# A change to a kernel

A Trainium2 kernel in raw Bass. Each change is traced through the code before it is run; then its result is given, and at the end why.

## The inputs

From the reference program:

~~~python
D_MODEL = 1024
BATCH = 1
SEQ = 256
DEPTH = 2
GRID_W = 64
CTX_LEN = 256
MIX_WIDTH = D_MODEL
A_WIDTH = MIX_WIDTH // 2
B_WIDTH = MIX_WIDTH - A_WIDTH
SHORT_CONV_W = 3
CONFORMER_CONV_W = 31
AB_IN = 3 * A_WIDTH + 2 * B_WIDTH
C_HEAD_DIM = 64
C_V_DIM = 2 * C_HEAD_DIM
C_HEADS = (MIX_WIDTH // 2) // C_V_DIM
C_QK = C_HEADS * 2 * C_HEAD_DIM
C_V = C_HEADS * C_V_DIM
HY_WIDTH = MIX_WIDTH - C_V
CD_IN = 2 * C_QK + C_V + 3 * HY_WIDTH
Q_BLOCK = 128
ROPE_THETA = 10000.0
HY_BANDS = 16
HY_EMB = 2 * HY_BANDS + 1
HY_ORDER = 64
HY_MIN_DECAY = math.log(1e-2) / 1.5
HY_MAX_DECAY = math.log(1e-2) / 0.3
N_EXPERTS = 16
EXPERT_FF = 1024
EC_CAPACITY = 2
NORM_EPS = 1e-6
SUBLN_EPS = 1e-5
NA_HEADS = 8
NA_HEAD_DIM = 64
NA_WIN_ROWS = 8
NA_WIN_COLS = 16
NA_QCOL_BLOCK = NA_WIN_COLS
NA_KCOL_BLOCK = 2 * NA_WIN_COLS
SW_HEADS = 8
SW_KV_HEADS = 2
SW_HEAD_DIM = 64
SW_WINDOW = 128
SW_BLOCK = 128
REL_BUCKETS = 32
REL_MAX_DIST = 128
D_FF = 2816
N_BRANCHES = 2
EPS = 1e-6
NEG = -1e30
def setup_inputs(seed=0):
    out = dict(first_inputs(seed))
    for name, value in second_inputs(seed + 1).items():
        if name != "x":
            out[name + "_2"] = value
    return out
def setup_inputs(seed=0):
    import zlib
    import numpy as np
    out = dict(_drawn_inputs(seed))
    spreads = {}
    factors = {'conv_b_bias': 7.278,
     'ln_b_g': 2.731,
     'ln_b_b': 8.0,
     'g_q': 4.969,
     'g_k': 5.701,
     'lam_q2': 8.0,
     'lam_k2': 6.277,
     'g_subln': 3.351,
     'hf_b1': 3.569,
     'hf_freq': 4.902,
     'hf_b2': 2.731,
     'mix_norm_2': 3.719,
     'b_gate_2': 8.0,
     'na_q_norm_2': 8.0,
     'na_k_norm_2': 8.0,
     'na_rpb_2': 4.141,
     'sw_q_norm_2': 8.0,
     'sw_k_norm_2': 8.0,
     'sw_sink_2': 8.0,
     't5_rel_table_2': 8.0}
    for name, (base, spread) in spreads.items():
        noise = np.random.default_rng([zlib.crc32(name.encode()), seed]).standard_normal(out[name].shape)
        drawn = base * np.exp(spread * noise) if base else spread * noise
        out[name] = jnp.asarray(drawn.astype(out[name].dtype))
    for name, factor in factors.items():
        out[name] = (out[name] * factor).astype(out[name].dtype)
    return out
~~~

## The kernel

This version passes the check below. Parts that the changes do not touch are left out, as marked.

~~~python
import math
from contextlib import contextmanager
import numpy as np
import concourse.bass as bass
from concourse import mybir
F32 = mybir.dt.float32
ACT = mybir.ActivationFunctionType
ALU = mybir.AluOpType
AX = mybir.AxisListType
ET = mybir.EngineType
P = 128
D = 1024
KB = D // P
T = 256
NS = 2
TT = T // P
# ... lines 17 to 19 left out
NE, CAP = 16, 32
# ... lines 21 to 33 left out
SLOTS, SLOT = 12, 2048
# ... lines 35 to 47 left out
LVEC, NLVEC = columns(("ffn1_norm", KB), ("mix_norm", KB), ("ffn2_norm", KB), ("b_gate", 2 * KB),
                      ("na_q_norm", 1), ("na_k_norm", 1), ("sw_q_norm", 1), ("sw_k_norm", 1))
KEPT, NKEPT = columns(("ident", P), ("ones", P), ("halves", P), ("rope_swap", P), ("slot_no", CAP))
# ... lines 51 to 71 left out
def pack_layer_vectors(a):
    lots = []
    for l in range(LAYERS):
        col = {n: blocks(a[n + "_2"][l]) for n in ("ffn1_norm", "mix_norm", "ffn2_norm", "b_gate")}
        col |= {n: twice(a[n + "_2"][l]) for n in ("na_q_norm", "na_k_norm", "sw_q_norm", "sw_k_norm")}
# ... lines 77 to 81 left out
def kept_constants():
    halves = np.kron(np.eye(2), np.ones((DH, DH)))
# ... lines 84 to 87 left out
    return np.concatenate([np.eye(P), np.ones((P, P)), halves, swap, slot_no], axis=1).astype(np.float32)
# ... lines 89 to 123 left out
class Count:
# ... lines 125 to 127 left out
    def step(self, ins, steps=1):
        ins.then_inc(self.sem, self.unit * steps)
        self.n += steps
        return self.here()
# ... lines 132 to 142 left out
class Queue:
# ... lines 144 to 149 left out
    def after(self, *marks, turn=None):
        for m in marks:
            if m is None:
                continue
            if isinstance(m, (list, tuple)):
                self.after(*m, turn=turn)
                continue
            if m.loop is None:
                v = m.value()
                if v == 0:
                    continue
                if self.past.get(m.count, 0) >= v or (m.count in self.past_turn):
                    continue
                self.past[m.count] = v
            elif turn is not None:
                v = m.value(turn)
            elif m.loop is self.loop:
                if self.past_turn.get(m.count, 0) >= m.n:
                    continue
                self.past_turn[m.count] = m.n
                v = m.value(self.turn)
            else:
                v = m.value(m.loop.turns - 1)
                if self.past.get(m.count, 0) >= v:
                    continue
                self.past[m.count] = v
            self.eng.wait_ge(m.count.sem, v)
    def done(self, ins):
        return self.count.step(ins)
    def last(self):
        return [c.here() for c in self.counts]
# ... lines 181 to 198 left out
def program(nc, a, out, known):
# ... lines 200 to 207 left out
    U = hold("normed", NS * KB * T)[:, :].rearrange("p (s k t) -> p s k t", s=NS, k=KB)
# ... lines 209 to 217 left out
    MAIN, SUB = 0, 1
    arena = hold("arena", ARENA)
    banks = [nc.alloc_psum_tensor(f"bank{b}", [P, 512], F32) for b in range(8)]
    bank_read = [None] * 8
# ... lines 222 to 227 left out
    ident, ones, halves = kept("ident"), kept("ones"), kept("halves")
    class Carve:
        def __init__(self, at=0, end=ARENA, mem=None):
            self.at, self.end, self.mem = at, end, arena[:, :] if mem is None else mem
        def __call__(self, *shape):
            n = math.prod(shape)
            self.at += n
            assert self.at <= self.end, (self.at, self.end)
            part = self.mem[:, self.at - n:self.at]
            if len(shape) == 1:
                return part
            names = "abcd"[:len(shape)]
            return part.rearrange(f"p ({' '.join(names)}) -> p {' '.join(names)}", **dict(zip(names, shape)))
    landed = [Count(nc, f"landed{s}", 16) for s in range(SLOTS)]
    chunks_read = Count(nc, "chunks_read")
    pe.counts.append(chunks_read)
    issued = [0]
    def fetch(src):
        slot, k = issued[0] % SLOTS, src.shape[0] // P
        issued[0] += 1
        if issued[0] > SLOTS:
            sp.after(Mark(chunks_read, issued[0] - SLOTS, chunks_read.loop))
        tile = ring[:, slot * SLOT:(slot + 1) * SLOT].rearrange("p (k n) -> p k n", k=k)
        return tile, landed[slot].step(nc.sync.dma_start(tile, src.rearrange("(k p) n -> p k n", p=P)))
    def meet():
        marks = [q.last() for q in (pe, act, dve)]
        for q in workers:
            q.after(marks)
    def mm(o, lhsT, rhs, start, stop):
        return nc.tensor.matmul(o, lhsT, rhs, start=start, stop=stop, skip_group_check=True)
# ... lines 258 to 260 left out
    def A(o, x, func, *marks, bias=None, scale=None, accum=None):
        act.after(*marks)
        kw = {}
        if bias is not None:
            kw["bias"] = bias
        if scale is not None:
            kw["scale"] = scale
        if accum is not None:
            kw["accum_out"] = accum
        return act.done(nc.scalar.activation(o, x, func, **kw))
# ... lines 271 to 273 left out
    def copy_v(o, x, *marks):
        dve.after(*marks)
        return dve.done(nc.vector.tensor_copy(o, x))
# ... lines 277 to 283 left out
        return dve.done(nc.vector.scalar_tensor_tensor(out=o, in0=x, scalar=s, in1=y, op0=op0, op1=op1))
# ... lines 285 to 289 left out
        return dve.done(nc.vector.tensor_reduce(o, x, AX.X, op, negate=negate))
# ... lines 291 to 296 left out
    def load(count, dst, src, q=act, after=()):
        q.after(*after)
        return count.step(q.eng.dma_start(dst, src))
# ... lines 300 to 303 left out
    carve = Carve(0, ARENA - NMIDDLE - 2048 - TT * 2 * T)
# ... lines 305 to 307 left out
    top = Carve(carve.end)
# ... lines 309 to 314 left out
    fill(eps_columns[:, MAIN:MAIN + 1], EPS)
    m_eps = fill(eps_columns[:, SUB:SUB + 1], SUB_EPS)
    m = fill(cond, 0.0)
    A(cond[:, :, 0], vec("c", 0, KB), ACT.Silu, m, m_vec)
    m_cond = A(cond[:, :, 1], vec("c_ctx", 0, KB), ACT.Silu)
# ... lines 320 to 323 left out
    def ada_steps(l, pair):
        bank = banks[ADA_BANK]
        pe.after(m_cond)
        pe.after(bank_read[ADA_BANK])
        for h in range(2):
            c0 = D * (2 * pair + h)
            for r in range(KB // 2):
                w, there = fetch(a["w_ada"][l, 2 * P * r:2 * P * (r + 1), c0:c0 + D])
                pe.after(there)
                for kk in range(2):
                    k = 2 * r + kk
                    for half in range(2):
                        j = 2 * h + half
                        ins = mm(bank[32 * j:32 * j + 32, :], cond[:, k, :],
                                 w[:, kk, 512 * half:512 * half + 512], k == 0, k == KB - 1)
                m = chunks_read.step(ins)
# ... lines 340 to 345 left out
        turned = ada_turned.rearrange("p (c j s) -> p c j s", c=4, j=4)
        m = bank_read[TURN_BANK] = copy_a(turned, banks[TURN_BANK][:, :].rearrange("p (c j m) -> p c j m", c=4, j=4)[:, :, :, 0:NS],
                                          pe.done(ins), turned_read[0])
        yield
        for j in range(4):
            sec, k = 2 * pair + j // 2, 4 * (j % 2)
            bias = vec("b_ada", (l * 6 + sec) * KB + k, 4).rearrange("p (k o) -> p k o", o=1).broadcast_to([P, 4, NS])
            done = VV(MOD[:, l, sec, k:k + 4, :], turned[:, :, j, :], bias, ALU.add, marks=[m, m_vec])
        turned_read[0] = done
        yield done
    def fold(l, n, m):
        g = vec("g_ffn" if n else "g_mix", l * KB, KB)
        for s in range(NS):
            m = STT(FOLD[:, l, n, :, s], MOD[:, l, 3 * n + 1, :, s], 1.0, g, ALU.add, ALU.mult, marks=[m])
        return m
# ... lines 361 to 376 stand in the diff
            for i, s in enumerate(streams):
                v = STT(U[:, s, k, :], H[:, s, k, :], FOLD[:, l, n, k, s:s + 1], rinv[:, i * T:i * T + T],
                        ALU.mult, ALU.mult, marks=[m])
                v = A(U[:, s, k, :], U[:, s, k, :], ACT.Identity, v, bias=MOD[:, l, 3 * n, k, s:s + 1])
            out.append(v)
        return out
    def columns_of(w, c0, n=SLOT // KB):
        return w[:, c0:c0 + n]
    sq, rinv, mean = carve(1024), carve(512), carve(512)
    GI, SG, CA = carve(512), carve(512), carve(512)
    PA, PB = carve(NS, T + 2), carve(NS, T + TAPS_B - 1)
    Z = carve(JB, NS * T)
    Y = carve(KB, NS * T)
    act.after(m_x, m_ctx)
    dve.after(m_x, m_ctx)
    pe.after(m_kept)
    m_rms = rms(5, (0, 1), sq, rinv)
    fold(0, 0, ada(0, 0))
    u_ready = modulated(0, 0, (0, 1), rinv, [m_rms, dve.last()])
# ... lines 396 to 414 left out
    def sine(o, x, m):
# ... lines 416 to 421 left out
        return A(o, x, ACT.Sin, m)
    def long_filter():
        freq = vec("hf_freq")[0:64, :]
        m = m_filter
        for w, rows, x, bias in ((fw1, 33, z, "hf_b1"), (fw2, 64, hid, "hf_b2")):
            pe.after(m, bank_read[5])
            m = pe.done(mm(banks[5][0:64, 0:T], w[0:rows, 0:64], x[0:rows, :], True, True))
# ... lines 429 to 433 left out
        for t in range(TT):
            pe.after(bank_read[5 + t])
            m = pe.done(mm(banks[5 + t][:, :], hid[0:64, t * P:t * P + P], fw3[0:64, :], True, True))
# ... lines 437 to 439 left out
        for f in range(4):
            b = 5 + f % 2
            pe.after(bank_read[b])
            for t in range(TT):
                ins = mm(banks[b][:, :], dft[:, t, f * P:f * P + P], htok[:, t, :], t == 0, t == TT - 1)
# ... lines 445 to 450 left out
    w_in = a["w_in_ab"][0]
    GROUP = {"gate_out": 0, "gate_in": 1, "val": 2, "glu_a": 3, "glu_g": 4}
    both = lambda x: x.rearrange("p (s t) -> p s t", s=NS)
    def tap(name, k, j):
        return vec(name, k * JB + j)
    for jp in range(JB // 2):
        w = {g: fetch(columns_of(w_in, AW * GROUP[g] + 256 * jp)) for g in ("gate_in", "val", "glu_g", "glu_a", "gate_out")}
        for jj in range(2):
            j, got = 2 * jp + jj, {}
            for b, (g, (tile, there)) in enumerate(w.items()):
                pe.after(there)
                pe.after(bank_read[b])
                for k in range(KB):
                    pe.after(u_ready[k])
                    ins = mm(both(banks[b][:, :]), tile[:, k, P * jj:P * jj + P], U[:, :, k, :], k == 0, k == KB - 1)
                got[g] = (chunks_read if jj else pe.count).step(ins)
                if g == "gate_in":
                    m_gi = bank_read[b] = copy_a(GI, banks[b][:, :], got[g], dve.last())
                elif g == "val":
                    m_pa = bank_read[b] = VV(PA[:, :, 1:T + 1], both(banks[b][:, :]), both(GI), ALU.mult,
                                             marks=[got[g], m_gi, m_pads, dve.last()])
                elif g == "glu_g":
                    m_sg = bank_read[b] = A(SG, banks[b][:, :], ACT.Sigmoid, got[g], dve.last())
# ... lines 474 to 476 left out
            next(filter_steps)
# ... lines 478 to 488 left out
    beside = ada_steps(1, 1)
    next(beside)
    pe.after(m_z)
    pe.after(bank_read[0])
    for j in range(JB):
        ins = mm(banks[0][:, :], ones, Z[:, j, :], j == 0, j == JB - 1)
    m_mean = bank_read[0] = TS(mean, banks[0][:, :], 1.0 / AW, ALU.mult, marks=[pe.done(ins)])
    read = [None, None]
    pe.after(bank_read[1])
    for j in range(JB):
        m = VV(Z[:, j, :], Z[:, j, :], mean, ALU.subtract, marks=[m_mean])
        pe.after(A(sq[:, 512 * (j % 2):512 * (j % 2) + 512], Z[:, j, :], ACT.Square, m, read[j % 2]))
        read[j % 2] = pe.done(mm(banks[1][:, :], ones, sq[:, 512 * (j % 2):512 * (j % 2) + 512], j == 0, j == JB - 1))
    bank_read[1], m = inverse_rms(rinv, banks[1][:, :], 1.0 / AW, MAIN, read[1])
    next(beside)
    for j in range(JB):
        v = VV(Z[:, j, :], Z[:, j, :], rinv, ALU.mult, marks=[m])
        m_y = A(Y[:, JB + j, :], Z[:, j, :], ACT.Silu, v, bias=vec("ln_b_b", j), scale=vec("ln_b_g", j))
    next(beside)
    def project_back(w, rhs, l, streams, m):
        pe.after(m)
        for c in range(KB // 2):
            tile, there = fetch(columns_of(w, 256 * c))
            pe.after(there)
            for half in range(2):
                n, b = 2 * c + half, 2 + (2 * c + half) % 4
                pe.after(bank_read[b])
                w_ = len(streams) * T
                for k in range(KB):
                    ins = mm(banks[b][:, 0:w_], tile[:, k, P * half:P * half + P], rhs[:, k, :], k == 0, k == KB - 1)
                m = (chunks_read if half else pe.count).step(ins)
                for i, s in enumerate(streams):
                    bank_read[b] = STT(H[:, s, n, :], banks[b][:, i * T:i * T + T], MOD[:, l, 2, n, s:s + 1],
                                       H[:, s, n, :], ALU.mult, ALU.add, marks=[m])
# ... lines 523 to 529 stand in the diff
        weights = [a["w_gate"], a["w_up"], a["w_down"]]
        def chunk(g, e, which, r):
# ... lines 532 to 537 stand in the diff
        OH = carve(2 * S, NE * CAP)
        OHW = carve(2 * S, NE * CAP)
        SW = carve(NE // EG, S * T)
        SG, HH, HT = carve(512), carve(512), carve(4, 2 * CAP * 2)
        AF, POS, tmp = carve(TT, S * NE), carve(TT, S * NE), carve(TT * S, NE)
        W0, W1, mask, cum = carve(T), carve(T), carve(T), carve(T)
# ... lines 544 to 552 stand in the diff
            for i, s in enumerate(streams):
                c = (t * S + i) * NE
                for k in range(KB):
                    pe.after(u_ready[k])
                    ins = mm(banks[0][:, c:c + NE], U[:, s, k, P * t:P * t + P],
                             vec("w_router", (l * KB + k) * NE, NE), k == 0, k == KB - 1)
        m = pe.done(ins)
        for i, s in enumerate(streams):
            for t in range(TT):
                for half in range(2):
                    b = 1 + (2 * t + half) % 4
                    pe.after(bank_read[b])
                    for c in range(4):
                        ins = turn_over(banks[b][:, P * c:P * c + P], U[:, s, 4 * half + c, P * t:P * t + P])
                    m_turn = bank_read[b] = copy_a(U2T[:, 2 * i + t, 512 * half:512 * half + 512], banks[b][:, :],
                                                   pe.done(ins), u_ready[-1])
        for step in beside[0:1]:
            step()
        logits = banks[0][:, 0:TT * S * NE].rearrange("p (a e) -> p a e", e=NE)
        af = AF.rearrange("p t (s e) -> p (t s) e", e=NE)
        wide = lambda x: x.rearrange("p (a o) -> p a o", o=1).broadcast_to([P, TT * S, NE])
        m = RED(mx, logits, ALU.max, marks=[m])
        m = bank_read[0] = VV(tmp, logits, wide(mx), ALU.subtract, marks=[m])
        m = A(tmp, tmp, ACT.Exp, m)
        m = RED(sm, tmp, ALU.add, marks=[m])
        m = RECIP(sm, sm, m)
        m_af = VV(af, tmp, wide(sm), ALU.mult, marks=[m])
        R = S * NE
# ... lines 581 to 583 left out
        m = bank_read[5] = copy_v(W0[0:R, :], banks[5][0:R, 0:T], pe.done(ins))
        for step in beside[1:2]:
            step()
# ... lines 587 to 601 left out
        m = bank_read[6] = copy_v(POS.rearrange("p t r -> p (t r)"), banks[6][:, 0:TT * R], pe.done(ins))
        for step in beside[2:]:
            step()
        slot_no = kept("slot_no").rearrange("p (o j) -> p o j", o=1).broadcast_to([P, NE, CAP])
        for i in range(S):
# ... lines 607 to 611 left out
        for g in range(NE // EG):
            b = 1 + g
            pe.after(bank_read[b])
            for i in range(S):
                for t in range(TT):
                    ins = turn_over(banks[b][:, (2 * i + t) * P:(2 * i + t + 1) * P], OHW[:, 2 * i + t, P * g:P * g + P], m_ohw)
            bank_read[b] = copy_a(SW[:, g, :], banks[b][:, 0:S * T], pe.done(ins))
        GATE, UP, TURN, DOWN, OUT = 0, 1, 3, 4, 5
        XE = U[:, 0].rearrange("p k (e m) -> p k e m", e=EG)
        fill(XE, 0.0, m_turn)
        swf = SW.rearrange("p g n -> p (g n)")
        with turns_of(nc, f"experts{l}", NE // EG, [*workers, sp],
                      [*(q.count for q in workers), chunks_read, *landed], known, made) as (loop, g):
            meet()
            m_xe = []
            for q, b in enumerate((2, 5, 6, 7)):
                for k in (2 * q, 2 * q + 1):
                    for i in range(S):
                        c = S * P * (k % 2) + P * i
                        for t in range(TT):
                            ins = mm(banks[b][:, c:c + P], U2T[:, 2 * i + t, P * k:P * k + P],
                                     OH[:, 2 * i + t, bass.ds(g * P, P)], t == 0, t == TT - 1)
                m = pe.done(ins)
                for k in (2 * q, 2 * q + 1):
                    got = banks[b][:, S * P * (k % 2):S * P * (k % 2) + S * P].rearrange("p (i e j) -> p i e j", i=S, e=EG)
                    to = XE[:, k].rearrange("p e (i j) -> p i e j", i=NS)[:, 0:S]
                    m_xe.append((copy_v if q % 2 else copy_a)(to, got, m))
            read = {b: m_xe for b in range(8)}
            for e in range(EG):
                for which, b in ((0, GATE), (1, UP)):
                    if e > 0:
                        pe.after(read[b])
                    for r in range(KB // 2):
                        w = chunk(g, e, which, r)
                        for kk in range(2):
                            k = 2 * r + kk
                            pe.after(m_xe[k])
                            for half in range(2):
                                ins = mm(banks[b][64 * half:64 * half + 64, :], XE[:, k, e, :],
                                         w[:, kk, 512 * half:512 * half + 512], k == 0, k == KB - 1)
                        m = chunks_read.step(ins)
                    if which == 0:
                        m_sg = read[b] = A(SG, banks[b][:, :], ACT.Silu, m, dve.last())
# ... lines 655 to 659 left out
                m_ht = read[TURN] = copy_v(HT.rearrange("p a b -> p (a b)"), banks[TURN][:, :], pe.done(ins))
                pe.after(m_ht, read[DOWN])
                for r in range(KB // 2):
                    w = chunk(g, e, 2, r)
                    for kk in range(2):
                        k = 2 * r + kk
                        half, c = divmod(k, 4)
                        for out_half in range(2):
                            ins = mm(banks[DOWN][64 * out_half:64 * out_half + 64, :], HT[:, c, 64 * half:64 * half + 64],
                                     w[:, kk, 512 * out_half:512 * out_half + 512], k == 0, k == KB - 1)
                    m = chunks_read.step(ins)
                for i in range(S):
                    for out_half, copy in ((0, copy_a), (1, copy_v)):
# ... lines 673 to 675 left out
                read[DOWN] = (act.last(), dve.last())
            pe.after(act.last(), dve.last())
            for n in range(KB):
                b = OUT + n % 3
                if n >= 3:
                    pe.after(read[b])
                for i in range(S):
                    ins = mm(banks[b][:, T * i:T * i + T], YG[:, i, P * n:P * n + P],
                             swf[:, bass.ds(g * (S * T) + T * i, T)], True, True)
                m = pe.done(ins)
                for i, s in enumerate(streams):
                    read[b] = STT(H[:, s, n, :], banks[b][:, T * i:T * i + T], MOD[:, l, 5, n, s:s + 1], H[:, s, n, :],
                                  ALU.mult, ALU.add, marks=[m])
        issued[0] = chunks_read.n
# ... lines 690 to 696 stand in the diff
    V = carve(NS * TT, HEADS * P)
    at_var = carve.at
    var = carve(3072)
    reuse = Carve(at_var, at_var + 3072)
    Y, PT = reuse(KB, T), reuse(2 * TT, TT * P)
    PROD, GO = carve(JB, T), carve(JB, T)
    UT = carve(TT, AW)
    sq = carve(1024)
    rinv = carve(512)
    pad, gated = carve(2, T + 2), UT[:, 0, :]
    t1, t2 = sq[:, 0:512], sq[:, 512:1024]
    head_stats, lam, gq8, gsub = carve(2, 16), carve(4), carve(1), carve(1)
    u_ready = modulated(1, 0, (0, 1), rinv, rms(7, (0, 1), sq, rinv))
    ctx_u = U[:, 1].rearrange("p k t -> p (k t)")
    ctx_h = H[:, 1].rearrange("p k t -> p (k t)")
    exps = [x.rearrange("p (b n) -> p b n", b=4) for x in (ctx_u, U[:, 0].rearrange("p k t -> p (k t)"))]
    UF = ctx_h.rearrange("p (b n) -> p b n", b=4)
    w_in = a["w_in_cd"][0]
# ... lines 715 to 719 left out
    m = pe.done(mm(banks[6][:, 0:2], ones, lam[:, 0:2], True, True))
    m = bank_read[6] = A(lam[:, 2:4], banks[6][:, 0:2], ACT.Exp, m)
    m_lam = STT(lam[:, 0:1], lam[:, 2:3], LAM_INIT, lam[:, 3:4], ALU.add, ALU.subtract, marks=[m])
    def rope(x, b, tmp, m):
        pe.after(bank_read[b])
        pe.after(m)
        m = pe.done(mm(banks[b][:, 0:T], kept("rope_swap"), x, True, True))
        m = bank_read[b] = VV(tmp, banks[b][:, 0:T], SIN, ALU.mult, marks=[m, m_middle, dve.last()])
        m2 = VV(x, x, COS, ALU.mult, marks=[pe.last()])
        return VV(x, x, tmp, ALU.add, marks=[m, m2])
# ... lines 730 to 737 left out
    def norm_heads(x, h, b, n, at, gain, m):
        flat, inv, b2 = sq[:, 512 * (h % 2):512 * (h % 2) + n], var[:, at:at + n], 4 + h % 2
        m = bank_read[b] = A(flat, banks[b][:, 0:n], ACT.Square, m, pe.last())
        pe.after(bank_read[b2], m)
        m = pe.done(mm(banks[b2][:, 0:n], halves, flat, True, True))
        bank_read[b2], m = inverse_rms(inv, banks[b2][:, 0:n], 1.0 / DH, MAIN, m)
        m = STT(x, x, gain, inv, ALU.mult, ALU.mult, marks=[m, m_gq])
        to_rope.append(lambda: roped.append(rope(x[:, 0:T], 6 + h % 2, rinv[:, T * (h % 2):T * (h % 2) + T], m)))
    def project_heads(c0, dst, var_at, rhs, n, gain):
        for c in range(2):
            tile, there = fetch(columns_of(w_in, c0 + 256 * c))
            pe.after(there)
            for half in range(2):
                h = b = 2 * c + half
                pe.after(bank_read[b])
                for k in range(KB):
                    pe.after(u_ready[k])
                    ins = mm(banks[b][:, 0:n], tile[:, k, P * half:P * half + P], rhs(k), k == 0, k == KB - 1)
                m = (chunks_read if half else pe.count).step(ins)
# ... lines 757 to 760 left out
    project_heads(512, K, 1024, lambda k: U[:, :, k, :], 512, vec("g_k"))
    tiles = [fetch(columns_of(w_in, 1024 + 256 * c)) for c in range(2)]
    for s in range(NS):
        for t in range(TT):
            b = 6 + t
            pe.after(bank_read[b])
            for c, (tile, there) in enumerate(tiles):
                pe.after(there)
                for k in range(KB):
                    ins = mm(banks[b][:, 256 * c:256 * c + 256], U[:, s, k, P * t:P * t + P], tile[:, k, :],
                             k == 0, k == KB - 1)
            m_v = chunks_read.step(ins, 2) if (s, t) == (NS - 1, TT - 1) else pe.done(ins)
            m_vcopy = bank_read[b] = copy_v(V[:, 2 * s + t, :], banks[b][:, :], m_v)
            catch_up()
    project_heads(0, Q, 0, lambda k: U[:, 0, k, :], T, gq8)
    def short_conv(c):
        for n, (first, dst) in enumerate(((512, PROD), (1024, None), (0, GO))):
            tile, there = fetch(columns_of(w_in, 1536 + first + 256 * c))
# ... lines 779 to 781 left out
            for half in range(2):
                for k in range(KB):
                    ins = mm(banks[b][:, T * half:T * half + T], tile[:, k, P * half:P * half + P], U[:, 0, k, :],
                             k == 0, k == KB - 1)
            m = chunks_read.step(ins)
            m = bank_read[b] = copy_a(pad[:, :, 1:T + 1], banks[b][:, :].rearrange("p (c t) -> p c t", c=2), m, dve.last())
# ... lines 788 to 796 left out
    fill(pad, 0.0, act.last())
    m_pad = dve.last()
# ... lines 799 to 803 left out
    def scores(h, e_free):
# ... lines 805 to 807 left out
        for b in range(4):
            pe.after(bank_read[b])
            got.append(pe.done(mm(banks[b][:, :], Q[64 * (b % 2):64 * (b % 2) + 64, h, P * (b // 2):P * (b // 2) + P],
                                  K[64 * (b % 2):64 * (b % 2) + 64, h, :], True, True)))
        for b in range(4):
            m = RED(stat[:, b, 0:1], banks[b][:, :], ALU.max, marks=[got[b], e_free], negate=True)
            m = bank_read[b] = A(E[:, b, :], banks[b][:, :], ACT.Exp, m, bias=stat[:, b, 0:1], accum=stat[:, b, 1:2])
# ... lines 815 to 822 left out
    def values(h, m):
# ... lines 824 to 833 left out
        for kb in range(4):
            ins = mm(banks[5][:, 0:T], V[:, kb, P * h:P * h + P], PT[:, kb, :], kb == 0, kb == 3)
        got = pe.done(ins)
        m = A(Y[:, h, :], banks[5][:, 0:T], ACT.Square, got)
        pe.after(m)
        m = pe.done(mm(banks[5][:, T:2 * T], ones, Y[:, h, :], True, True))
        _, m = inverse_rms(Y[:, h, :], banks[5][:, T:2 * T], 1.0 / P, SUB, m)
        bank_read[5] = STT(Y[:, h, :], banks[5][:, 0:T], gsub, Y[:, h, :], ALU.mult, ALU.mult, marks=[m, m_gsub])
        return turned
    def spectrum(m):
# ... lines 844 to 850 left out
        for f in range(4):
            b = 6 + f % 2
            pe.after(bank_read[b])
            for t in range(TT):
                ins = mm(banks[b][:, :], dft[:, t, P * f:P * f + P], UT[:, t, :], t == 0, t == TT - 1)
            m = bank_read[b] = copy_v(UF[:, f, :], banks[b][:, :], pe.done(ins))
# ... lines 857 to 865 left out
    def back_in_time(m):
        pe.after(m, m_middle)
        for blk in range(JB):
            b = 6 + blk % 2
            pe.after(bank_read[b])
            for f in range(4):
                ins = mm(banks[b][:, 0:T], UF[:, f, P * blk:P * blk + P], idft[:, f, :], f == 0, f == 3)
# ... lines 873 to 876 left out
    p0 = scores(0, pe.last())
    m_prod = short_conv(1)
    p1 = scores(1, pe.last())
# ... lines 880 to 886 left out
    attention_done = [q.last() for q in (pe, act, dve)]
    values(3, p3)
    carve = Carve()
# ... lines 890 to 895 left out
    by_the_way = Carve(0, KB * T, ctx_u)
# ... lines 897 to 901 left out
            load(in_late, hot, a["late"][:, 1024:1536], pool),
            load(in_late, table[0:32, :], a["t5_rel_table_2"], pool)][-1]
    project_back(a["w_out_cd"][0], Y, 1, (0,), [m_hy, dve.last()])
    pe.after(bank_read[0])
    pe.after(late)
    m = pe.done(mm(banks[0][0:SW_H, :], table[0:32, :], hot[0:32, :], True, True))
    m = bank_read[0] = copy_a(dist[0:SW_H, :], banks[0][0:SW_H, :], m)
    scratch = nc.dram_tensor("distance_bias", (SW_H, 2 * T), F32, kind="Internal").ap()
    m = load(out_dist, scratch, dist[0:SW_H, :], pool, [m])
    for t in range(TT):
        pairs = bass.AP(tensor=scratch.tensor, offset=P - P * t, ap=[[1, P], [2 * T, SW_H], [1, T]])
        m_pairs = load(in_bias, SW_BIAS[:, :, t, :], pairs, pool, [m])
    for t in range(TT):
        pool.after(m_pairs)
# ... lines 916 to 922 stand in the diff
    OUT2 = U[:, 1]
    merged = H[:, 1]
    free_g = Carve(0, 2 * KB * T, GATES.rearrange("p n t -> p (n t)"))
    var, rinv = free_g(13, T), free_g(T)
    sg = [GATES.rearrange("p n t -> p (n t)")[:, 512 * n:512 * n + 512] for n in range(2)]
    heads = Carve(0, FB * T, HID.rearrange("p n t -> p (n t)"))
    QA, KA, QS, KS, KSX = heads(4, T), heads(4, T), heads(4, T), heads(T), heads(T)
    VA, VS = heads(TT, 512), heads(TT, P)
    sq = spare[:, 0:1024]
    SC = [spare[:, 512 * n:512 * n + 512].rearrange("p (t k) -> p t k", t=TT) for n in range(2)]
    PT = [spare[:, 1024 + 512 * n:1536 + 512 * n].rearrange("p (k q) -> p k q", k=TT) for n in range(2)]
    g8 = small[:, 0:2]
    stats = small[:, 16:16 + 16 * 8]
    in_bias_na = counted("in_na_bias")
    def now(name, i=0):
        c = LVEC[name][0] + i
        return cur[:, c:c + 1]
# ... lines 940 to 948 left out
        return x.rearrange("p (n q) -> p n q", q=P)[:, :, ::-1]
    with turns_of(nc, "layers", LAYERS, [*workers, sp],
                  [*(q.count for q in workers), chunks_read, *landed, in_bias_na], known, made) as (loop, l):
        meet()
        first = issued[0]
        read = {b: None for b in range(8)}
        def chunk(w, rows, cols):
            tile, there = fetch(w[l, rows, cols])
            pe.after(there)
            return tile
        def wide(w, c):
            return chunk(w, slice(0, D), slice(256 * c, 256 * c + 256))
        h_ready = [None] * KB
        m = copy_v(cur[:, :], lvec_mem[:, bass.ds(l * NLVEC, NLVEC)], m_layers)
# ... lines 963 to 976 stand in the diff
            pe.after(read[b])
            for half in range(halves_):
                for k in range(KB):
                    pe.after(ready[k])
# ... lines 981 to 989 stand in the diff
                m = project(wide(gate, c), b, ready)
                m_s = read[b] = A(sg[c % 2], banks[b][:, :], ACT.Silu, m, dve.last())
                m = project(wide(up, c), 2 + b, ready)
                m_h = read[2 + b] = VV(HID[:, 2 * c:2 * c + 2, :].rearrange("p n t -> p (n t)"), banks[2 + b][:, :],
                                       sg[c % 2], ALU.mult, marks=[m, m_s])
            pe.after(*(read[b] for b in range(4, 8)))
            for c in range(FB // 2):
                w = chunk(down, slice(256 * c, 256 * c + 256), slice(0, D))
                pe.after(m_h)
                for kk in range(2):
                    k = 2 * c + kk
                    for n in range(KB):
                        ins = mm(banks[4 + n // 2][:, T * (n % 2):T * (n % 2) + T], w[:, kk, P * n:P * n + P],
                                 HID[:, k, :], k == 0 and n % 2 == 0, k == FB - 1)
                m = chunks_read.step(ins, 1 + (idle if c == FB // 2 - 1 else 0))
            for p in range(KB // 2):
                h_ready[2 * p] = h_ready[2 * p + 1] = read[4 + p] = STT(h0[:, 2 * p:2 * p + 2, :], banks[4 + p][:, :].rearrange("p (n t) -> p n t", n=2), 0.5,
                                  h0[:, 2 * p:2 * p + 2, :], ALU.mult, ALU.add, marks=[m])
            return returned
        def na_bias():
            m_rpb = load_na_bias(l)
            for t in range(TT):
                pool.after(m_rpb, late)
                m = pool.done(nc.gpsimd.tensor_tensor(
# ... lines 1014 to 1022 stand in the diff
            to, got = sq[:, 512 * slot:512 * slot + w], banks[b][:, 0:w]
            if queries:
                to, got = reversed_queries(to), got.rearrange("p (n q) -> p n q", q=P)
            m = read[b] = A(to, got, ACT.Square, m, pe.last())
            pe.after(m, read[6])
            m = pe.done(mm(banks[6][:, 0:w], halves, sq[:, 512 * slot:512 * slot + w], True, True))
            inv = var[:, v:v + n, :].rearrange("p n t -> p (n t)")
            read[6], m = inverse_rms(inv, banks[6][:, 0:w], 1.0 / DH, MAIN, m)
            return STT(dst, dst, gain, inv, ALU.mult, ALU.mult, marks=[m, m_g8])
        flip = [0]
        def next_bank():
            flip[0] ^= 1
            return 4 + flip[0]
        w_in = a["w_in_2"]
        def heads_in(dst, v, first_chunk, gain, queries=False):
            nonlocal later
            for c in range(2):
                b = next_bank()
                m = project(wide(w_in, first_chunk + c), b, ready)
                if later:
                    later()
                to, got = dst[:, 2 * c:2 * c + 2, :].rearrange("p n t -> p (n t)"), banks[b][:, :]
                if queries:
                    to, got = reversed_queries(to), got.rearrange("p (n q) -> p n q", q=P)
                m = read[b] = copy_v(to, got, m)
                part = dst[:, 2 * c:2 * c + 2, :].rearrange("p n t -> p (n t)")
# ... lines 1049 to 1054 stand in the diff
            pe.after(read[b])
            for c in range(2):
                for k in range(KB):
# ... lines 1058 to 1081 stand in the diff
            if half == 0:
                gate_tile[0] = wide(w_in, 9 + c)
            b = next_bank()
            pe.after(read[b])
            for k in range(KB):
                ins = mm(banks[b][:, 0:T], gate_tile[0][:, k, P * half:P * half + P], U[:, 0, k, :], k == 0, k == KB - 1)
            m = (chunks_read if half else pe.count).step(ins)
            read[b] = A(GATES[:, n, :], banks[b][:, 0:T], ACT.Sigmoid, m, m_normed, bias=now("b_gate", n))
        m_normed = copy_v(KSX[0:DH, :], KS[DH:P, :], m_ks)
        m_normed = copy_v(KSX[DH:P, :], KS[0:DH, :], m_ks)
        NA, SW = 0, 1
        work = [(kind, h) for kind in (NA, SW) for h in range(NA_H)]
        probs_read = [None, None]
        def scores(n):
            kind, h = work[n]
            p0, blk, b, i = DH * (h % 2), h // 2, n % 2, n % 2
            q = (QS if kind else QA)[p0:p0 + DH, blk, :]
            if kind:
                k = (KS if (h // 4) == h % 2 else KSX)[p0:p0 + DH, :]
# ... lines 1101 to 1103 left out
            for t in range(TT):
                ins = mm(banks[b][:, T * t:T * t + T], q[:, P * t:P * t + P], k, True, True)
            m = pe.done(ins)
            bias = (SW_BIAS if kind else NA_BIAS)[:, h]
            m = read[b] = VV(SC[i], banks[b][:, :].rearrange("p (t k) -> p t k", t=TT), bias, ALU.add,
                             marks=[m, m_na_bias, m_sw_bias, probs_read[i]])
# ... lines 1110 to 1112 left out
            if kind:
                m = TS(top, top, -1.0, ALU.mult, small[:, 2 + h:3 + h], ALU.max, marks=[m, m_sink])
                m = TS(top, top, -1.0, ALU.mult, marks=[m])
                A(extra, top, ACT.Exp, m, bias=small[:, 2 + h:3 + h])
            for t in range(TT):
                m_e = A(SC[i][:, t, :], SC[i][:, t, :], ACT.Exp, m, bias=top[:, t:t + 1], accum=total[:, t:t + 1])
# ... lines 1119 to 1134 left out
        def values(n, m):
            kind, h = work[n]
            p0, blk, i = DH * (h % 2), h // 2, n % 2
            pe.after(m, read[3], m_va, m_vs)
            for k in range(TT):
                v = VS[:, k, DH * (h // 4):DH * (h // 4) + DH] if kind else VA[:, k, DH * h:DH * h + DH]
                ins = mm(banks[3][p0:p0 + DH, 0:T], v, PT[i][:, k, :], k == 0, k == TT - 1)
# ... lines 1142 to 1154 left out
        m_attn = act.last()
# ... lines 1156 to 1160 left out
        for p in range(KB // 2):
            c, off = divmod(p, 2)
            got = []
            for branch in range(2):
                b = 2 * (p % 2) + branch
                pe.after(read[b])
                for half in range(2):
                    for k in range(4):
                        ins = mm(banks[b][:, T * half:T * half + T],
                                 tiles[2 * branch + c][:, k, 256 * off + P * half:256 * off + P * half + P],
                                 OUT2[:, 4 * branch + k, :], k == 0, k == 3)
                got.append(chunks_read.step(ins, 4) if (p, branch) == (KB // 2 - 1, 1) else pe.done(ins))
            for branch in range(2):
                b = 2 * (p % 2) + branch
                g = GATES[:, KB * branch + 2 * p:KB * branch + 2 * p + 2, :].rearrange("p n t -> p (n t)")
                m = read[b] = VV(t1[branch], banks[b][:, :], g, ALU.mult, marks=[got[branch], m_attn, dve.last()])
            m = VV(merged[:, 2 * p:2 * p + 2, :].rearrange("p n t -> p (n t)"), t1[0], t1[1], ALU.add, marks=[m])
        pe.after(m)
        for c in range(KB // 2):
            tile, b = wide(a["w_out_2"], c), c % 4
            pe.after(read[b])
            for half in range(2):
                for k in range(KB):
                    ins = mm(banks[b][:, T * half:T * half + T], tile[:, k, P * half:P * half + P], merged[:, k, :],
                             k == 0, k == KB - 1)
            m = chunks_read.step(ins)
# ... lines 1187 to 1195 stand in the diff
    sp.after([q.last() for q in workers], m_layers)
    sent.step(nc.sync.dma_start(out.rearrange("(k p) t -> p k t", p=P), h0))
    sp.after(Mark(sent, sent.n))
    return made
_WEIGHTS = ["w_ada", "w_in_ab", "w_out_ab", "w_in_cd", "w_out_cd", "w_gate", "w_up", "w_down", "hf_w1", "hf_w2",
            "hf_w3", "sw_sink_2", "t5_rel_table_2", "na_rpb_2", "ffn1_w_gate_2", "ffn1_w_up_2", "ffn1_w_down_2",
            "w_in_2", "w_branch_na_2", "w_branch_sw_2", "w_out_2", "ffn2_w_gate_2", "ffn2_w_up_2", "ffn2_w_down_2"]
def lay_out(inputs):
    given = {n: np.asarray(v) for n, v in inputs.items()}
    out = {n: np.ascontiguousarray(given[n]) for n in _WEIGHTS}
    out["x_t"] = np.ascontiguousarray(given["x"][0].T)
    out["ctx_t"] = np.ascontiguousarray(given["ctx"][0].T)
    out["vectors"] = pack_vectors(given)
    out["layer_vectors"] = pack_layer_vectors(given)
# ... lines 1210 to 1212 left out
def kernel(**inputs):
# ... lines 1214 to 1216 left out
    def build(known):
# ... lines 1218 to 1220 left out
        out = nc.dram_tensor("out", (D, T), F32, kind="ExternalOutput").ap()
# ... lines 1222 to 1226 left out
~~~

## The check

Each version is built for the chip and then run in the instruction-level simulator with its race detector on. The run must end, and the outputs must be finite and agree with the reference within bounds. A version can fail by a data race, a semaphore race, a deadlock, NaN or inf, wrong values, a read of memory that it has not written, or a refusal by the build. The simulator fills memory that was never written with NaN and refuses most reads of bytes that still belong to an earlier tile.

## Change 1, to the kernel above

~~~diff
--- before.py
+++ after.py
@@ -361,16 +361,20 @@
     def inverse_rms(o, total, scale, eps, m):
         read = A(o, total, ACT.Sqrt, m, m_eps, bias=eps_columns[:, eps:eps + 1], scale=scale)
         return read, RECIP(o, o, read)
-    def rms(b, streams, sq, rinv):
+    def sum_squares(b, streams, sq, ready=None):
         w, lo, read = len(streams) * T, streams[0], [None, None]
         pe.after(bank_read[b])
         for k in range(KB):
             part = sq[:, 512 * (k % 2):512 * (k % 2) + w]
             pe.after(A(part.rearrange("p (s t) -> p s t", t=T), H[:, lo:lo + len(streams), k, :], ACT.Square,
-                       read[k % 2]))
+                       read[k % 2], ready and ready[k]))
             read[k % 2] = pe.done(mm(banks[b][:, 0:w], ones, part, k == 0, k == KB - 1))
-        bank_read[b], m = inverse_rms(rinv[:, 0:w], banks[b][:, 0:w], 1.0 / D, MAIN, read[(KB - 1) % 2])
+        return read[1]
+    def inverse_root(b, w, rinv, m):
+        bank_read[b], m = inverse_rms(rinv[:, 0:w], banks[b][:, 0:w], 1.0 / D, MAIN, m)
         return m
+    def rms(b, streams, sq, rinv):
+        return inverse_root(b, len(streams) * T, rinv, sum_squares(b, streams, sq))
     def modulated(l, n, streams, rinv, m):
         out = []
         for k in range(KB):
@@ -523,7 +527,7 @@
     fold(0, 1, ada_done[0, 2])
     fold(1, 0, ada_done[1, 0])
     project_back(a["w_out_ab"][0], Y, 0, (0, 1), m_y)
-    def moe(l, streams, beside=()):
+    def moe(l, streams, sq, beside=()):
         S = len(streams)
         lo = streams[0]
         assert 3 * D * D == SLOTS * P * SLOT
@@ -532,6 +536,8 @@
             w, there = fetch(weights[which][l, g * EG + e, 2 * P * r:2 * P * (r + 1), :])
             pe.after(there)
             return w
+        dve_last = dve.last()
+        m_sum = sum_squares(7, streams, sq, [dve_last] * KB)
         meet()
         carve = Carve(ADA_END, BLOCK1_END)
         U2T = carve(2 * S, D)
@@ -544,9 +550,8 @@
         m8, ones_row = carve(8), carve(T)
         mx, sm = carve(TT * S), carve(TT * S)
         YG = OHW[:, 0:2 * S, :].rearrange("p (s h) n -> p s (h n)", s=S)
-        sq = Carve(0, 1024, U2T.rearrange("p a b -> p (a b)")[:, 0:1024])(1024)
         rinv = HT.rearrange("p a b -> p (a b)")
-        u_ready = modulated(l, 1, streams, rinv, rms(7, streams, sq, rinv))
+        u_ready = modulated(l, 1, streams, rinv, inverse_root(7, S * T, rinv, m_sum))
         fill(ones_row, 1.0)
         pe.after(bank_read[0])
         for t in range(TT):
@@ -690,7 +695,7 @@
         for b in range(8):
             bank_read[b] = [act.last(), dve.last()]
     last_ada = ada_steps(1, 2)
-    moe(0, (0, 1), beside=(lambda: next(last_ada), lambda: next(last_ada), lambda: fold(1, 1, next(last_ada))))
+    moe(0, (0, 1), sq, beside=(lambda: next(last_ada), lambda: next(last_ada), lambda: fold(1, 1, next(last_ada))))
     meet()
     carve = Carve(0, BLOCK1_END)
     Q, K = carve(HEADS, T), carve(HEADS, NS * T)
@@ -916,7 +921,7 @@
         m_sw_bias = pool.done(nc.gpsimd.tensor_tensor(
             SW_BIAS[:, :, t, :], SW_BIAS[:, :, t, :],
             sw_mask[:, t, :].rearrange("p (o k) -> p o k", o=1).broadcast_to([P, SW_H, T]), ALU.add))
-    moe(1, (0,))
+    moe(1, (0,), sq)
     meet()
     h0 = H[:, 0]
     spare = H[:, 1].rearrange("p k t -> p (k t)")
@@ -963,14 +968,13 @@
         m_sink = copy_v(small[:, 2:2 + SW_H], sink_mem[:, bass.ds(l * SW_H, SW_H)])
         m = TS(g8[:, 0:1], now("na_q_norm"), DH ** -0.5, ALU.mult, marks=[m])
         m_g8 = TS(g8[:, 1:2], now("sw_q_norm"), DH ** -0.5, ALU.mult)
-        def normed(name, b):
-            rd = [None, None]
-            pe.after(read[b])
-            for k in range(KB):
-                part = sq[:, 512 * (k % 2):512 * (k % 2) + T]
-                pe.after(A(part, h0[:, k, :], ACT.Square, rd[k % 2], h_ready[k]))
-                rd[k % 2] = pe.done(mm(banks[b][:, 0:T], ones, part, k == 0, k == KB - 1))
-            read[b], m = inverse_rms(rinv, banks[b][:, 0:T], 1.0 / D, MAIN, rd[1])
+        def sums(b, sq):
+            bank_read[b] = read[b]
+            return b, sum_squares(b, (0,), sq, h_ready)
+        def normed(name, sums_at):
+            b, m_sum = sums_at
+            m = inverse_root(b, T, rinv, m_sum)
+            read[b] = bank_read[b]
             return [STT(U[:, 0, k, :], h0[:, k, :], now(name, k), rinv, ALU.mult, ALU.mult, marks=[m])
                     for k in range(KB)]
         def project(tile, b, ready, halves_=2):
@@ -981,9 +985,9 @@
                     ins = mm(banks[b][:, T * half:T * half + T], tile[:, k, P * half:P * half + P], U[:, 0, k, :],
                              k == 0, k == KB - 1)
             return (chunks_read if halves_ == 2 else pe.count).step(ins)
-        def ffn(n, idle=0, beside=lambda: None):
+        def ffn(n, sums_at, idle=0, beside=lambda: None):
             gate, up, down = (a[f"ffn{n}_w_{x}_2"] for x in ("gate", "up", "down"))
-            ready = normed(f"ffn{n}_norm", 7)
+            ready = normed(f"ffn{n}_norm", sums_at)
             returned = beside()
             for c in range(FB // 2):
                 b = c % 2
@@ -1014,9 +1018,10 @@
                     NA_BIAS[:, :, t, :], NA_BIAS[:, :, t, :],
                     NA_MASK[:, t, :].rearrange("p (o k) -> p o k", o=1).broadcast_to([P, NA_H, T]), ALU.add))
             return m
-        m_na_bias = ffn(1, beside=na_bias)
+        m_na_bias = ffn(1, sums(7, sq), beside=na_bias)
+        sums_at = sums(0, sq)
         meet()
-        ready = normed("mix_norm", 7)
+        ready = normed("mix_norm", sums_at)
         n_var, later, m_v2 = 0, None, None
         def head_norms(b, n, v, m, slot, dst, gain, queries=False):
             w = T * n
@@ -1049,6 +1054,20 @@
                 later = lambda b=b, c=c, m=m, part=part: head_norms(b, 2, v + 2 * c, m, flip[0], part, gain, queries)
         heads_in(QA, 0, 0, g8[:, 0:1], True)
         heads_in(KA, 4, 2, now("na_k_norm"))
+        heads_in(QS, 8, 6, g8[:, 1:2], True)
+        tile = wide(w_in, 8)
+        b = next_bank()
+        m = project(tile, b, ready, 1)
+        later()
+        m = copy_v(KS, banks[b][:, 0:T], m)
+        later = lambda b=b, m=m, slot=flip[0]: head_norms(b, 1, 12, m, slot, KS, now("sw_k_norm"))
+        b = 3
+        pe.after(read[b])
+        for t in range(TT):
+            for k in range(KB):
+                ins = mm(banks[b][:, P * t:P * t + P], U[:, 0, k, P * t:P * t + P], tile[:, k, P:2 * P], k == 0, k == KB - 1)
+        m = chunks_read.step(ins)
+        m_vs = read[b] = copy_v(VS.rearrange("p t n -> p (t n)"), banks[b][:, 0:T], m)
         tiles = [wide(w_in, 4), wide(w_in, 5)]
         for t in range(TT):
             b = next_bank()
@@ -1058,24 +1077,9 @@
                     ins = mm(banks[b][:, 256 * c:256 * c + 256], U[:, 0, k, P * t:P * t + P], tiles[c][:, k, :],
                              k == 0, k == KB - 1)
             m = chunks_read.step(ins, 2) if t == TT - 1 else pe.done(ins)
-            if later:
-                later()
-                later = None
+            if t == 0:
+                m_ks = later()
             m_va = read[b] = copy_v(VA[:, t, :], banks[b][:, :], m)
-        heads_in(QS, 8, 6, g8[:, 1:2], True)
-        tile = wide(w_in, 8)
-        b = next_bank()
-        m = project(tile, b, ready, 1)
-        later()
-        m = copy_v(KS, banks[b][:, 0:T], m)
-        m_ks = head_norms(b, 1, 12, m, flip[0], KS, now("sw_k_norm"))
-        b = next_bank()
-        pe.after(read[b])
-        for t in range(TT):
-            for k in range(KB):
-                ins = mm(banks[b][:, P * t:P * t + P], U[:, 0, k, P * t:P * t + P], tile[:, k, P:2 * P], k == 0, k == KB - 1)
-        m = chunks_read.step(ins)
-        m_vs = read[b] = copy_v(VS.rearrange("p t n -> p (t n)"), banks[b][:, 0:T], m)
         gate_tile = [None]
         def gates(n):
             c, half = divmod(n, 2)
@@ -1187,9 +1191,10 @@
             h_ready[2 * c] = h_ready[2 * c + 1] = read[b] = VV(
                          h0[:, 2 * c:2 * c + 2, :].rearrange("p n t -> p (n t)"),
                          h0[:, 2 * c:2 * c + 2, :].rearrange("p n t -> p (n t)"), banks[b][:, :], ALU.add, marks=[m])
+        sums_at = sums(6, QA.rearrange("p n t -> p (n t)"))
         meet()
         idle = -(issued[0] + 3 * FB // 2 - first) % SLOTS
-        ffn(2, idle)
+        ffn(2, sums_at, idle)
         issued[0] += idle
     issued[0] = chunks_read.n
     sent = counted("sent")
~~~

### Trace

1. Hunks in order.
- `rms` becomes `sum_squares` (ACT squares into `sq`, PE sums into bank b) plus `inverse_root` (ACT Sqrt, DVE reciprocal).
- `moe` takes `sq` and issues the sums into bank 7 before its `meet()`. Its old alias of `sq` on U2T goes, and both calls pass the caller's `sq`.
- In the layer loop, `normed` becomes `sums` plus `normed`. `ffn` takes `sums_at`. The mix norm sums in bank 0 before `meet()`.
- QS, KS and VS move ahead of VA. The KS norm is deferred through `later`, and VS uses bank 3.
- The ffn2 sums use bank 6 and QA's bytes, before `meet()`.

2. Does the split keep the arithmetic? `read[k % 2]` alternates over k = 0..7, so `return read[1]` is the k=7 matmul, the group's last, which the old `read[(KB - 1) % 2]` also named. With one stream w is 256, so `part` becomes [P,1,256] and `H[:, 0:1, k, :]` matches. In `ready and ready[k]`, a list of eight entries is truthy even if all are None, and `after` skips None and flattens lists. `inverse_root` takes `rinv[:, 0:w]`; in moe 0 that is 512 columns, and HT holds 4·128 = 512.

3. moe 0. ACT's first squares wait on `dve_last`, taken after every STT of `project_back`, so H is final. Who last read `sq`? The layer-norm matmuls into bank 1. ACT's Sqrt there waited on `read[1]`, the j=3 matmul, whose PE count also covers j=2. For k=2 the square of half 0 waits on the k=0 matmul, and for k=7 half 1 waits on k=5. Bank 7 is taken after `bank_read[7]`, and `inverse_root` replaces that entry before any `beside` step runs.

4. U2T and the other moe tiles may lie over the old `sq`. Their first writes follow `meet()`, whose marks include PE's last sum. `rinv` (HT) is first written after it too. `modulated` still receives the reciprocal's mark.

5. moe 1. The name `sq` now means the second block's `carve(1024)`. Summing the printed carves with four heads: 1024 + 2048 + 2048 + 3072 + 1024 + 1024 + 1024 puts it at 11264..12288. Earlier users were ACT, PE and DVE (`t1`, `t2`, `norm_heads`). The final `project_back` STTs follow the PE work, and ACT waits for all of DVE. Could a pool load (`SW_BIAS`, `sw_mask`) lie on those columns? The carve lines after `carve = Carve()` are left out, so this cannot be settled; no printed line places a live tile there.

6. Layer loop, ffn1. `sums(7, sq)` sets `bank_read[7]` from `read[7]`, None after `meet()`. `sq` here is `spare[:, 0:1024]`. All `h_ready` are None on entry, and the previous turn's h0 writes are covered by the loop-head `meet()`. `normed` then writes `read[7] = bank_read[7]`, so the down projection's waits on banks 4..7 see the Sqrt.

7. Mix sums before `meet()`. Bank 0 was last used by the gate at c=10 (b = 0), and `read[0]` is its Silu; PE waits on it. ACT reads h0 block k after `h_ready[k]`, filled by ffn1's STTs for all of p = 0..3. The earlier `sq` readers were waited for by ffn1's Sqrt through `m_sum`. `rinv` shares GATES with `sg`, but its write stays after `meet()`. The scores' later write to bank 0 comes after projections that waited on U, which waited on the reciprocal, which waited on that Sqrt.

8. Banks through the reorder, flip starting at 0: QA 5,4; KA 5,4; QS 5,4; KS 5; VS 3; VA 4,5; first gate 4. KS's projection into 5 waits on `read[5]`, which the QS c=0 norm set when `later()` ran at c=1. That Square waits on the DVE copy, so both readers are covered. Bank 4 at VA t=0 waits on the QS c=1 Square, run by the `later()` after the KS projection.

9. KS's `copy_v` does not set `read[5]` and its norm is deferred. Does anything write bank 5 in between? VS goes to bank 3 without a flip, and VA t=0 to bank 4. Then `m_ks = later()` sets `read[5]`, and VA t=1 waits on it. The lambda binds b=5 and slot=1 at creation; its Square also waits on `pe.last()`, so sq[512:768] is free. PE's t=0 work is already issued ahead, so no cycle forms.

10. `var` rows: QS 8..11, KS 12 of 13. The t=1 pass does not call `later`, and nothing remains pending. Removed `later()` calls: KA's last norm now runs in the first QS pass, so all are still executed. `m_ks` is the KS STT, awaited by both KSX copies. `m_normed` is later in DVE's count than every head norm, so gates overwrite `var` safely.

11. Bank 3: VS waits on `read[3]`, the ffn1 `up` reader. `values` waits on `read[3]`, `m_va` and `m_vs`. Ring order: chunks 0,1,2,3,6,7,8,4,5,9... are fetched in that order and released in the same order. Chunk 8 releases once after VS, 4 and 5 together with `step(ins, 2)`. Totals match, so `idle` is unchanged.

12. ffn2 sums: QA is 4·256 = 1024 columns, enough for two halves. ACT writes wait on `h_ready[k]`, set by the `w_out_2` VVs after their matmuls. The Trainium skill states that matmuls complete in program order, so the score reads of QA precede. PE waits on `read[6]`. HID overwrites QA only after `meet()`, and `read[6]` is refreshed before the down projection.

13. Each changed path on the page closes. The riskiest access is ACT's write of `sq` ahead of `meet()`: for moe its DVE ordering is closed by `m_sum = sum_squares(7, streams, sq, [dve_last] * KB)`, and for KS by `m_ks = later()` before bank 5 is reused. The residual doubt is the unprinted placement of the late loads beside moe 1's `sq`. A pass is expected.

Verdict before the run: it passes the check (chance of passing: 80 in 100).

### Result

The version passed the check.

## Why change 1 passed

A near version failed with a data race:

~~~text
PsumBankConflict: PSUM bank conflict (core 0): PE WRITE(bank7) and the earlier DVE READ(bank7) both use PSUM bank 7, partitions 0-31, and nothing orders them: the earlier instruction is DVE instruction #784 and engine PE is only synchronized with DVE instructions through #781.
[cut]
~~~

From that version to this one:

~~~diff
--- before.py
+++ after.py
@@ -969,6 +969,11 @@
         m = TS(g8[:, 0:1], now("na_q_norm"), DH ** -0.5, ALU.mult, marks=[m])
         m_g8 = TS(g8[:, 1:2], now("sw_q_norm"), DH ** -0.5, ALU.mult)
-        def normed(name, m_sum):
-            m = inverse_root(7, T, rinv, m_sum)
+        def sums(b, sq):
+            bank_read[b] = read[b]
+            return b, sum_squares(b, (0,), sq, h_ready)
+        def normed(name, sums_at):
+            b, m_sum = sums_at
+            m = inverse_root(b, T, rinv, m_sum)
+            read[b] = bank_read[b]
             return [STT(U[:, 0, k, :], h0[:, k, :], now(name, k), rinv, ALU.mult, ALU.mult, marks=[m])
                     for k in range(KB)]
@@ -981,7 +986,7 @@
                              k == 0, k == KB - 1)
             return (chunks_read if halves_ == 2 else pe.count).step(ins)
-        def ffn(n, m_sum, idle=0, beside=lambda: None):
+        def ffn(n, sums_at, idle=0, beside=lambda: None):
             gate, up, down = (a[f"ffn{n}_w_{x}_2"] for x in ("gate", "up", "down"))
-            ready = normed(f"ffn{n}_norm", m_sum)
+            ready = normed(f"ffn{n}_norm", sums_at)
             returned = beside()
             for c in range(FB // 2):
@@ -1014,9 +1019,8 @@
                     NA_MASK[:, t, :].rearrange("p (o k) -> p o k", o=1).broadcast_to([P, NA_H, T]), ALU.add))
             return m
-        bank_read[7] = None
-        m_na_bias = ffn(1, sum_squares(7, (0,), sq), beside=na_bias)
-        m_sum = sum_squares(7, (0,), sq, h_ready)
+        m_na_bias = ffn(1, sums(7, sq), beside=na_bias)
+        sums_at = sums(0, sq)
         meet()
-        ready = normed("mix_norm", m_sum)
+        ready = normed("mix_norm", sums_at)
         n_var, later, m_v2 = 0, None, None
         def head_norms(b, n, v, m, slot, dst, gain, queries=False):
@@ -1188,8 +1192,8 @@
                          h0[:, 2 * c:2 * c + 2, :].rearrange("p n t -> p (n t)"),
                          h0[:, 2 * c:2 * c + 2, :].rearrange("p n t -> p (n t)"), banks[b][:, :], ALU.add, marks=[m])
-        m_sum = sum_squares(7, (0,), QA.rearrange("p n t -> p (n t)"), h_ready)
+        sums_at = sums(6, QA.rearrange("p n t -> p (n t)"))
         meet()
         idle = -(issued[0] + 3 * FB // 2 - first) % SLOTS
-        ffn(2, m_sum, idle)
+        ffn(2, sums_at, idle)
         issued[0] += idle
     issued[0] = chunks_read.n
~~~

The easiest place to break is the mix-norm sum, which change 1 issues before `meet()`. ffn1's four closing STTs read banks 4 to 7, one per p, and the p = 3 STT reads bank 7.

The near version summed into bank 7 there with `m_sum = sum_squares(7, (0,), sq, h_ready)`. Its `pe.after(bank_read[b])`, with b = 7, saw only the entry left by ffn1's `inverse_root`, an older Sqrt, because the STTs record themselves in `read`. PE's first matmul also waits on the k = 0 Square, which waited on `h_ready[0]`, the p = 0 STT. Four STTs in a row fit the message: PE is synchronized through #781 (likely p = 0), while #784 (likely p = 3) still reads bank 7. The message gives the engines, bank and ids, not the source lines.

The passing version calls `sums(0, sq)`. Its `bank_read[b] = read[b]` hands over the loop's own record: for bank 0, the gate Silu at c = 10. `read[b] = bank_read[b]` hands the Sqrt back for later users.

The deciding rule is on the Trainium skill's page "PSUM — Partial Sum Buffer": two engines may not touch one bank and quadrant at once. The simulator's check enforces it, as the message shows. That page reports measured collisions on trn2 for a TensorE write against a VectorE read; neither version of this kernel is shown run on a chip.

The trace in hindsight. The forecast was right. Step 7 decided it: bank 0's last reader is the c = 10 Silu, recounted from FB = 22 (D_FF / P = 2816 / 128; FB's own line is left out) and b = c % 2, and PE waits on it through `bank_read[b] = read[b]`. Step 6 closes the return path into the down projection. Step 5 rested on left-out carve lines, and step 12's bank 6 history passes through unprinted lines; the pass settles both for the simulator only. Step 13 named `sq` and KS as the riskiest access, whereas the near failure lay in the bank handover that steps 6 and 7 had closed.

To carry over. When a PSUM write moves ahead of a full meeting of engines, check that the record it waits on names the bank's latest reader, especially where two tables such as `bank_read` and `read` track the same banks.
